# A change to a kernel

A Trainium2 kernel in Tile. Each change is traced through the code before it is run; then its result is given, and at the end why.

## The inputs

From the reference program:

~~~python
D_MODEL = 1024
BATCH = 1
SEQ = 1024
DEPTH = 1
DEC_BATCH = 1
DEC_SEQ = 256
PAST_LEN = 128
GRID_W = 64
GDN_HEADS = 4
GDN_DK = 128
GDN_DV = 128
CONV_K = 5
CHUNK = 64
ATT_HEADS = 4
ATT_KV_HEADS = 2
ATT_HD = 128
ATT_GROUP = ATT_HEADS // ATT_KV_HEADS
Q_BLOCK = 128
ROPE_THETA = 10000.0
D_FF = 4 * D_MODEL
EPS = 1e-6
GDN_QK = GDN_HEADS * GDN_DK
GDN_VW = GDN_HEADS * GDN_DV
GDN_CONV_W = 2 * GDN_QK + GDN_VW
ATT_Q = ATT_HEADS * ATT_HD
ATT_KV = ATT_KV_HEADS * ATT_HD
MIX_WIDTH = GDN_VW + ATT_Q
IN_SIZES = (GDN_CONV_W, GDN_VW, GDN_HEADS, GDN_HEADS, GDN_HEADS, GDN_HEADS, ATT_Q, ATT_KV, ATT_KV)
IN_WIDTH = sum(IN_SIZES)
kernel_name = "hybrid_bidir_gdn_axial_gqa_encoder"
_drawn_inputs = setup_inputs
def setup_inputs(seed: int = 0) -> dict:
    key = jax.random.key(seed)
    ks = jax.random.split(key, 20)
    f32 = jnp.float32
    def gain(k, shape):
        return 1.0 + 0.1 * jax.random.normal(k, shape, f32)
    dt = jnp.exp(jax.random.uniform(ks[6], (DEPTH, 2, GDN_HEADS), f32, math.log(0.001), math.log(0.1)))
    dt_bias = dt + jnp.log(-jnp.expm1(-dt))
    A_log = jnp.log(jax.random.uniform(ks[7], (DEPTH, 2, GDN_HEADS), f32, 1.0, 16.0))
    return {
        "x_prompt": jax.random.normal(ks[0], (BATCH, SEQ, D_MODEL), f32),
        "x_sample": jax.random.normal(ks[1], (DEC_BATCH, DEC_SEQ, D_MODEL), f32),
        "norm_mix_pre": gain(ks[2], (DEPTH, D_MODEL)),
        "w_in": jax.random.normal(ks[3], (DEPTH, D_MODEL, IN_WIDTH), f32) * D_MODEL ** -0.5,
        "conv_w": jax.random.normal(ks[4], (DEPTH, CONV_K, GDN_CONV_W), f32) * CONV_K ** -0.5,
        "A_log_f": A_log[:, 0],
        "A_log_b": A_log[:, 1],
        "dt_bias_f": dt_bias[:, 0],
        "dt_bias_b": dt_bias[:, 1],
        "gdn_norm_w": gain(ks[8], (DEPTH, GDN_DV)),
        "q_norm_w": gain(ks[9], (DEPTH, ATT_HD)),
        "k_norm_w": gain(ks[10], (DEPTH, ATT_HD)),
        "w_out": jax.random.normal(ks[11], (DEPTH, MIX_WIDTH, D_MODEL), f32) * MIX_WIDTH ** -0.5,
        "norm_mix_post": gain(ks[12], (DEPTH, D_MODEL)),
        "norm_mlp_pre": gain(ks[13], (DEPTH, D_MODEL)),
        "w_up": jax.random.normal(ks[14], (DEPTH, D_MODEL, D_FF), f32) * D_MODEL ** -0.5,
        "w_down": jax.random.normal(ks[15], (DEPTH, D_FF, D_MODEL), f32) * D_FF ** -0.5,
        "norm_mlp_post": gain(ks[16], (DEPTH, D_MODEL)),
    }
def setup_inputs(seed=0):
    import zlib
    import numpy as np
    out = dict(_drawn_inputs(seed))
    spreads = {}
    factors = {'q_norm_w': 3.855, 'k_norm_w': 3.766}
    for name, (base, spread) in spreads.items():
        noise = np.random.default_rng([zlib.crc32(name.encode()), seed]).standard_normal(out[name].shape)
        drawn = base * np.exp(spread * noise) if base else spread * noise
        out[name] = __import__('jax').numpy.asarray(drawn.astype(out[name].dtype))
    for name, factor in factors.items():
        out[name] = (out[name] * factor).astype(out[name].dtype)
    return out
~~~

## The kernel

This version passes the check below. Parts that the changes do not touch are left out, as marked.

~~~python
import math
from contextlib import ExitStack
import numpy as np
import concourse.bass as bass
import concourse.tile as tile
from concourse import mybir
F32 = mybir.dt.float32
F32R = mybir.dt.float32r
BF16 = mybir.dt.bfloat16
I32 = mybir.dt.int32
AF = mybir.ActivationFunctionType
ALU = mybir.AluOpType
AX = mybir.AxisListType
PSUM = bass.MemoryType.PSUM
DRAM = bass.MemoryType.DRAM
DM = 1024
NT = 10
TOK = 1280
NPR = 8
H = 4
KD = 8
FF = 4096
# ... lines 23 to 35 stand in the diff
    "a2 a2 a3 a3 a7 a7"
)
def consts():
    idx = np.arange(128)
    ident = np.eye(128, dtype=np.float32)
    lt = (idx[:, None] < idx[None, :]).astype(np.float32)
    le = (idx[:, None] <= idx[None, :]).astype(np.float32)
    cst = np.concatenate([ident, lt, lt.T, le, le.T], axis=1)
    t = np.arange(1024)
    inv = 10000.0 ** (-np.arange(32, dtype=np.float64) / 32)
    row = inv[:, None] * (t // 64)[None, :]
    col = inv[:, None] * (t % 64)[None, :]
    cos = np.concatenate([np.cos(row)] * 2 + [np.cos(col)] * 2)
    sin = np.concatenate([-np.sin(row), np.sin(row), -np.sin(col), np.sin(col)])
    rope = np.stack([cos, sin], axis=1).astype(np.float32)
    return np.ascontiguousarray(cst), np.ascontiguousarray(rope)
def build(ctx, tc, I, O):
    nc = tc.nc
    V, S, G, T, SP = nc.vector, nc.scalar, nc.gpsimd, nc.tensor, nc.sync
    def pool(name, bufs=1, side=None, space=None):
        kw = {}
        if side:
            kw["side"] = side
        if space is not None:
            kw["space"] = space
        return tc.tile_pool(name=name, bufs=bufs, **kw)
    def f32(ap):
        return ap.bitcast(F32)
    def split(hi, lo, src, heng=None, leng=None):
        (S.copy if heng is None else heng)(hi, src)
        (V if leng is None else leng).tensor_tensor(lo, src, f32(hi), ALU.subtract)
    def rsqrt(p, out, ss, n, inv_n, tag, x_out=None):
# ... lines 68 to 71 left out
        V.tensor_scalar(x, ss, inv_n, EPS, ALU.mult, ALU.add)
        V.tensor_scalar(xh, x, -0.5, None, ALU.mult)
        V.tensor_scalar(t.bitcast(I32), x.bitcast(I32), 1, None, ALU.logical_shift_right)
        V.tensor_scalar(y.bitcast(I32), t.bitcast(I32), -1.0, MAGIC, ALU.mult, ALU.add)
        for i in range(3):
# ... lines 77 to 81 left out
            V.scalar_tensor_tensor(out if i == 2 else y, t, 1.5, y, ALU.add, ALU.mult)
    const = ctx.enter_context(pool("const"))
    gcs = ExitStack()
    gc = gcs.enter_context(pool("gc", side="right"))
    ps = ctx.enter_context(pool("ps", space=PSUM))
    pst = ExitStack()
    ps2 = [pst.enter_context(pool("ps2", space=PSUM))]
    dr = ctx.enter_context(pool("dr", space=DRAM))
    eps = const.tile([128, 1], F32, name="eps")
    G.memset(eps, EPS)
    z_d = dr.tile([TOK, 512], F32, name="z_d")
    aqkv_d = [dr.tile([128, TOK], F32, name=f"aqkv{j}_d") for j in range(6)]
    arot_d = [dr.tile([128, TOK], F32, name=f"arot{j}_d") for j in range(8)]
    scale = 128.0 ** -0.5
    og_d = dr.tile([TOK, 512], F32, name="og_d")
    vis_d = [dr.tile([128, NT, 9, 128], F32, name=f"vis{h}_d") for h in range(H)]
    oT_d = dr.tile([128, NT, 4, 128], F32, name="oT_d")
    x1_d = dr.tile([TOK, DM], F32, name="x1_d")
    def mm_tile(name="mm"):
        return ps.tile([128, 512], F32, tag="mm", name=name, bufs=3)
    def b_tile(tag, bufs, own=None):
# ... lines 103 to 105 left out
    tr_tile = b_tile("tr", 2, ps)
    tq_tile = b_tile("tq", 1)
    iv_tile = b_tile("iv", 1)
    at_tile = b_tile("at", 1)
    ch_tile = b_tile("ch", 2)
    po_tile = b_tile("po", 1)
    pd_tile = b_tile("pd", 3)
    def x_rows(t):
        return I["x_prompt"][t * 128:(t + 1) * 128] if t < NPR else I["x_sample"][(t - NPR) * 128:(t - NPR + 1) * 128]
    def y_rows(t):
        return O["y_prompt"][t * 128:(t + 1) * 128] if t < NPR else O["y_sample"][(t - NPR) * 128:(t - NPR + 1) * 128]
    tstack = ExitStack()
    tp_ = tstack.enter_context(pool("tp"))
    hstack = ExitStack()
    hp = hstack.enter_context(pool("hp"))
    h_hi = hp.tile([128, KD, TOK], F32R, name="h_hi")
    h_lo = hp.tile([128, KD, TOK], F32R, name="h_lo")
    gates = gc.tile([128, NT, 16], F32, name="gates")
    nstack = ExitStack()
    xp = nstack.enter_context(pool("xp", side="right"))
    xstack = ExitStack()
    xs = xstack.enter_context(pool("xs", side="right"))
    def x_load(t):
        x = xs.tile([128, DM], F32, tag="x", name="x", bufs=3)
        SP.dma_start(out=x, in_=x_rows(t))
        return x
    x = x_load(0)
    ident = const.tile([128, 128], F32, name="ident")
    SP.dma_start(out=ident, in_=I["c_cst"][:, 0:128])
    wpre = xs.tile([128, DM], F32, name="wpre")
    SP.dma_start(out=wpre, in_=I["norm_mix_pre"].partition_broadcast(128))
    def to_T(p, xn, d_hi, d_lo, t):
        for g in range(2):
            tp = tr_tile("xt")
            for k in range(4):
                T.transpose(tp[:, k * 128:(k + 1) * 128], xn[:, (g * 4 + k) * 128:(g * 4 + k + 1) * 128], ident)
            src = tp.rearrange("p (k c) -> p k c", k=4)
            hi = d_hi[:, g * 4:g * 4 + 4, t * 128:(t + 1) * 128]
            lo = d_lo[:, g * 4:g * 4 + 4, t * 128:(t + 1) * 128]
            split(hi, lo, src)
    def x_proc(t, x):
        junk = xs.tile([128, DM], F32, tag="junk", name="junk", bufs=1)
        ss = xs.tile([128, 1], F32, tag="ss", name="ss", bufs=3)
        S.activation(junk, x, AF.Square, accum_out=ss)
        rs = xs.tile([128, 1], F32, tag="rs", name="rs", bufs=3)
        rsqrt(xs, rs, ss, 1, 1.0 / DM, "n0")
        xn = xs.tile([128, DM], F32, tag="xn", name="xn", bufs=2)
        V.scalar_tensor_tensor(xn, x, rs, wpre, ALU.mult, ALU.mult)
        to_T(xs, xn, h_hi, h_lo, t)
    w_in = I["w_in"]
    def load_block(segs):
        wts = []
        for k in range(KD):
            raw = xp.tile([128, 512], F32, tag="wraw", name="wraw", bufs=4)
            o = 0
            for c0, n in segs:
                SP.dma_start(out=raw[:, o:o + n], in_=w_in[k * 128:(k + 1) * 128, c0:c0 + n])
                o += n
            whi = xp.tile([128, 512], F32R, tag="whi", name="whi", bufs=8)
            wlo = xp.tile([128, 512], F32R, tag="wlo", name="wlo", bufs=8)
            split(whi, wlo, raw, leng=G)
            wts.append((whi, wlo))
        return wts
    def nat_mm(t, wts):
        tk = slice(t * 128, (t + 1) * 128)
        pm = mm_tile("pn")
        for k in range(KD):
            whi, wlo = wts[k]
            T.matmul(pm, lhsT=h_hi[:, k, tk], rhs=whi, start=(k == 0), stop=False)
            T.matmul(pm, lhsT=h_hi[:, k, tk], rhs=wlo, start=False, stop=False)
            T.matmul(pm, lhsT=h_lo[:, k, tk], rhs=whi, start=False, stop=(k == KD - 1))
        return pm
    def nat_z(t, wts):
        tk = slice(t * 128, (t + 1) * 128)
        pm = nat_mm(t, wts)
        th = xp.tile([128, 512], F32, tag="th", name="th", bufs=2)
        S.activation(th, pm, AF.Tanh, scale=0.5)
        zs = xp.tile([128, 4, 128], F32, tag="zs", name="zs", bufs=2)
        V.scalar_tensor_tensor(zs.rearrange("p a b -> p (a b)"), th, 1.0, pm, ALU.add, ALU.mult)
        G.tensor_tensor(zs, zs, gw[:, None, :].to_broadcast([128, 4, 128]), ALU.mult)
        SP.dma_start(out=z_d[tk], in_=zs.rearrange("p a b -> p (a b)"))
# ... lines 187 to 189 left out
    SP.dma_start(out=gw, in_=I["gdn_norm_w"].partition_broadcast(128))
    G.tensor_scalar(gw, gw, 0.5, None, ALU.mult)
# ... lines 192 to 196 left out
    SP.dma_start(out=incl, in_=I["c_cst"][:, 384:640].rearrange("p (a b) -> p a b", a=2))
    m_le, m_ge = incl[:, 0], incl[:, 1]
    strict = gc.tile([128, 2, 128], F32R, name="strict")
    G.dma_start(out=strict, in_=I["c_cst"][:, 128:384].rearrange("p (a b) -> p a b", a=2))
# ... lines 201 to 203 left out
    V.tensor_copy(identr, ident)
# ... lines 205 to 207 left out
    G.memset(ones1, 1.0)
# ... lines 209 to 213 left out
    SP.dma_start(out=rows, in_=I["conv_w"].rearrange("k (c p) -> (k c) p", p=128))
    nrow = xp.tile([2, 2, 128], F32, name="nrow")
    for i, nm in enumerate(("q_norm_w", "k_norm_w")):
        SP.dma_start(out=nrow[i:i + 1, 0], in_=I[nm][None, :])
# ... lines 218 to 220 left out
    pw = tr_tile("pw")
    T.transpose(pw[:, 0:60], rows, ident[0:60, 0:60])
    for i in range(2):
        T.transpose(pw[:, 64 + 2 * i:66 + 2 * i], nrow[:, i], ident[0:2, 0:2])
# ... lines 225 to 227 left out
    gw_raw = xp.tile([128, KD, 16], F32, name="gw_raw")
    SP.dma_start(out=gw_raw, in_=w_in[:, 2048:2064].rearrange("(k p) c -> p k c", p=128))
    gw2 = xp.tile([128, KD, 32], F32R, name="gw2")
    split(gw2[:, :, 0:16], gw2[:, :, 16:32], gw_raw)
    for t0, n in ((0, 512), (512, 512), (1024, 256)):
        pg = mm_tile("pg")
        for k in range(KD):
            T.matmul(pg[0:32, :n], lhsT=gw2[:, k], rhs=h_hi[:, k, t0:t0 + n], start=(k == 0), stop=False)
        for k in range(KD):
            T.matmul(pg[0:16, :n], lhsT=gw2[:, k, 0:16], rhs=h_lo[:, k, t0:t0 + n], start=False, stop=(k == KD - 1))
        gT = xp.tile([32, 512], F32, tag="gT", name="gT", bufs=2)
        V.tensor_copy(gT[:, :n], pg[0:32, :n])
        pt = tr_tile("gtr")
        for j in range(n // 128):
            T.transpose(pt[:, j * 32:(j + 1) * 32], gT[:, j * 128:(j + 1) * 128], ident[0:32, 0:32])
# ... lines 243 to 245 left out
        S.copy(tmp[:, :m], pv[:, :, 0:16])
        V.tensor_tensor(gates[:, t0 // 128:t0 // 128 + m], tmp[:, :m], pv[:, :, 16:32], ALU.add)
    xstack.close()
    nstack.close()
    gst = ExitStack()
    gts = ExitStack()
    gt = gts.enter_context(pool("gt", side="right"))
    ab = gt.tile([128, 2, 8], F32, name="ab")
    for i, nm in enumerate(("A_log_f", "A_log_b", "dt_bias_f", "dt_bias_b")):
        SP.dma_start(out=ab[:, i // 2, (i % 2) * 4:(i % 2) * 4 + 4], in_=I[nm].partition_broadcast(128))
    na = gt.tile([128, 8], F32, name="na")
    S.activation(na, ab[:, 0], AF.Exp)
# ... lines 258 to 264 left out
    S.activation(u0, u0, AF.Exp)
    V.tensor_scalar(u0, u0, 1.0, None, ALU.add)
    V.reciprocal(beta, u0)
    V.tensor_tensor(u0, gates[:, :, 8:16], ab[:, 1][:, None, :].to_broadcast([128, NT, 8]), ALU.add)
# ... lines 269 to 303 left out
    def proj_T(c, dst, segs):
        wts = []
        for g in range(2):
            raw = tp_.tile([128, 4, 128], F32, tag="wraw", name="wraw", bufs=2)
            SP.dma_start(out=raw, in_=w_in[g * 512:(g + 1) * 512, c:c + 128].rearrange("(k p) c -> p k c", p=128))
            whi = tp_.tile([128, 4, 128], F32R, tag="whi", name="whi", bufs=3)
            wlo = tp_.tile([128, 4, 128], F32R, tag="wlo", name="wlo", bufs=3)
            split(whi, wlo, raw)
            wts.append((whi, wlo))
        for t0, n, c0 in segs:
            pm = mm_tile("pt")
            for k in range(KD):
                whi, wlo = (w[:, k % 4] for w in wts[k // 4])
# ... lines 317 to 320 left out
    def sum_sq(p, tp, n, ss):
        for j in range(n):
            junk = p.tile([128, 128], BF16, tag="gj", name="gj", bufs=1)
            S.activation(junk, tp[:, j * 128:(j + 1) * 128], AF.Square, accum_out=ss[:, j:j + 1])
    att = {}
    def att_proj(j):
# ... lines 327 to 332 left out
        raw = tp_.tile([128, TOK], F32, tag="cp", name="araw", bufs=2)
# ... lines 334 to 340 left out
        for t0 in range(0, NT, 4):
            n = min(4, NT - t0)
            tp = at_tile("at")
# ... lines 344 to 347 left out
            else:
                cs = slice(t0 * 128, (t0 + n) * 128)
# ... lines 350 to 354 left out
        rs = rsa[:, j]
        rsqrt(gp, rs, ssa[:, j], NT, 1.0 / 128, "na")
        w = nw[:, j // 4]
        for c0, n in ((0, 1024), (1024, 256)):
            cs = slice(c0, c0 + n)
# ... lines 360 to 362 left out
        if j >= 4:
            for t0 in range(0, NT, 4):
# ... lines 365 to 369 left out
                cs = slice(t0 * 128, (t0 + n) * 128)
# ... lines 371 to 374 left out
        SP.dma_start(out=arot_d[j], in_=raw)
    def conv_proj(ct, dst):
        cp = tp_.tile([128, 1286], F32, tag="cp", name="cp", bufs=2)
        for c0 in (0, 1026, 1284):
# ... lines 379 to 390 left out
    def gdn_qk(h):
# ... lines 392 to 395 left out
        for t0 in range(0, NT, 4):
            n = min(4, NT - t0)
            tp = tq_tile("kt")
# ... lines 399 to 409 left out
        for t0 in range(0, NT, 4):
            n = min(4, NT - t0)
            tp = tq_tile("qt")
# ... lines 413 to 432 left out
    def gdn_v(h):
# ... lines 434 to 436 left out
        for t0 in range(0, NT, 4):
            n = min(4, NT - t0)
            tp = tq_tile("vt")
# ... lines 440 to 448 left out
        for t0, n in ((0, 2), (2, 2), (4, 2), (6, 2), (8, 2)):
# ... lines 450 to 473 left out
    def gdn_sub(h):
# ... lines 475 to 482 left out
        SP.dma_start(out=c_d[:, 0], in_=Ct)
        SP.dma_start(out=c_d[:, 1], in_=Cc[:, 1])
# ... lines 485 to 488 left out
        for p in range(31, 0, -1):
            n = 32 - p
            prod = gp.tile([80, 256], F32, tag="prod", name="prod", bufs=2)
# ... lines 492 to 497 left out
    def gdn_lev(h):
        C, Rm = Cs[h], Rms[h]
        r_d = dr.tile([80, 32, 32], F32, tag="r_d", name="r_d", bufs=2)
        SP.dma_start(out=r_d, in_=Rm)
# ... lines 502 to 520 left out
        py = iv_tile("py")[:, 0:320].rearrange("p (t c) -> p t c", t=NT)
# ... lines 522 to 541 left out
        for t0 in (0, 5):
# ... lines 543 to 548 left out
        for t0 in (0, 5):
# ... lines 550 to 556 left out
        SP.dma_start(out=vis_d[h][:, :, 1], in_=C[:, :, 1])
        SP.dma_start(out=vis_d[h][:, :, 8], in_=C[:, :, 0])
# ... lines 559 to 569 left out
    def vis_load(h, i, ts):
        both = []
        for d in range(2):
            vis = gp.tile([128, 6, 128], F32, tag="vis", name="vis", bufs=10)
            src = vis_d[h][:, ts[d], 3 - 3 * d:9 - 3 * d]
# ... lines 575 to 579 left out
    nstack = ExitStack()
# ... lines 581 to 583 left out
        SP.dma_start(out=x, in_=arot_d[j][:, c0:c0 + n])
        split(hi, lo, x, leng=leng)
    def load_k(kv):
        hi = ap.tile([128, TOK], F32R, tag="k_hi", name="k_hi", bufs=2)
        lo = ap.tile([128, TOK], F32R, tag="k_lo", name="k_lo", bufs=2)
        for c0, n in ((0, 512), (512, 512), (1024, 256)):
            load_rot(4 + kv, c0, n, hi[:, c0:c0 + n], lo[:, c0:c0 + n], V)
        return hi, lo
    def load_v(kv):
        hi = ap.tile([128, NT, 128], F32R, tag="v_hi", name="v_hi", bufs=2)
        lo = ap.tile([128, NT, 128], F32R, tag="v_lo", name="v_lo", bufs=2)
        fl = lambda a: a.rearrange("p t c -> p (t c)")
        for c0, n in ((0, 512), (512, 512), (1024, 256)):
# ... lines 597 to 599 left out
        return ps.tile([128, 512], F32, tag="mm", name="ps_s", bufs=3)
    def p_slots():
        while True:
            for tag, n in (("wraw", 2), ("whi", 3), ("wlo", 3)):
                for _ in range(n):
                    yield tp_.tile([128, 512], F32, tag=tag, name="P", bufs=n)
            for _ in range(NPB):
                yield ap.tile([128, 512], F32, tag="P", name="P", bufs=NPB)
            for tag, n in (("cp", 2), ("cy", 1)):
                for _ in range(n):
                    x = tp_.tile([128, 2, 512], F32, tag=tag, name="P", bufs=n)
                    yield x[:, 0]
                    yield x[:, 1]
    P_slots = p_slots()
    def att_S(k, qc, j, t0, n, q0, q):
# ... lines 615 to 618 left out
        tk = slice((q - q0) * 128, (q - q0 + 1) * 128)
# ... lines 620 to 622 left out
        for i, c0 in enumerate(range(0, nk, kw)):
            pm = s_tile()
            ck = slice(t0 * 128 + c0, t0 * 128 + c0 + kw)
            T.matmul(pm[:, :kw], lhsT=q_hi[:, tk], rhs=k_hi[:, ck], start=True, stop=False)
            T.matmul(pm[:, :kw], lhsT=q_hi[:, tk], rhs=k_lo[:, ck], start=False, stop=False)
            T.matmul(pm[:, :kw], lhsT=q_lo[:, tk], rhs=k_hi[:, ck], start=False, stop=True)
            V.tensor_reduce(mx[:, i:i + 1], pm[:, :kw], AX.X, ALU.max)
            halves.append(pm)
        nh = len(halves)
        V.scalar_tensor_tensor(mx[:, 0:1], mx[:, 0:1], mx[:, nh - 1:nh], nsa[:, j, q:q + 1], ALU.max, ALU.mult)
        Pt = [next(P_slots) for _ in halves]
        for i, pm in enumerate(halves):
            S.activation(Pt[i][:, :kw], pm[:, :kw], AF.Exp, bias=mx[:, 0:1], scale=rsa[:, j, q:q + 1],
                         accum_out=sm[:, i:i + 1])
        if nh == 2:
            V.tensor_tensor(sm[:, 0:1], sm[:, 0:1], sm[:, 1:2], ALU.add)
        V.reciprocal(sm[:, 0:1], sm[:, 0:1])
        for x in Pt:
            G.tensor_tensor(x[:, :kw], x[:, :kw], sm[:, 0:1].to_broadcast([128, kw]), ALU.mult)
        return Pt
    def att_PV(v, t0, n, c, Ps, po):
        v_hi, v_lo = v
        w = len(Ps) * 128
        tp = tr_tile("ptr")
        for i, Pt in enumerate(Ps):
            T.transpose(tp[:, i * 128:(i + 1) * 128], Pt[c // 4][:, c % 4 * 128:c % 4 * 128 + 128], ident)
        p_hi = ap.tile([128, 512], F32R, tag="p_hi", name="p_hi", bufs=3)
        p_lo = ap.tile([128, 512], F32R, tag="p_lo", name="p_lo", bufs=3)
        split(p_hi[:, :w], p_lo[:, :w], tp[:, :w])
# ... lines 652 to 657 left out
    def load_q(i):
        kv, g, t0, n, q0 = groups[i]
        w = min(4, n) * 128
        hi = ap.tile([128, 512], F32R, tag="q_hi", name="q_hi", bufs=3)
        lo = ap.tile([128, 512], F32R, tag="q_lo", name="q_lo", bufs=3)
        load_rot(2 * kv + g, q0 * 128, w, hi[:, :w], lo[:, :w], G)
        qcs[i] = (hi, lo)
    def all_S():
        for i, (kv, g, t0, n, q0) in enumerate(groups):
            pend[i] = []
            for q in range(q0, q0 + min(4, n)):
                pend[i].append(att_S(ks[kv], qcs[i], 2 * kv + g, t0, n, q0, q))
                yield
    stream = all_S()
    def open_S(i):
        return sum(len(x) for j, p in pend.items() if j >= i for x in p)
    def need_S(i):
        while i < NGR and len(pend.get(i, ())) < min(4, groups[i][3]):
            next(stream)
# ... lines 677 to 681 left out
    pst = ExitStack()
    ps2[0] = pst.enter_context(pool("ps3", space=PSUM))
# ... lines 684 to 686 left out
    def step(h, q, i, ts, n):
        last = i == n - 1
        vs = []
        for d, vis in enumerate(ahead.pop((h, q, i), None) or vis_load(h, i, ts)):
            qT, kT, vn = (vis[:, 3 * d + a] for a in range(3))
            A, Y, kn = (vis[:, a] for a in ((4, 5, 3), (0, 1, 2))[d])
            vs.append((qT, kT, kn, vn, A, Y))
        rs = [v[3] for v in vs]
        o1 = None
        St = state.get((h, q))
        if i:
# ... lines 698 to 703 left out
            for d in range(2):
                hd = 4 * d + h
                r = gp.tile([128, 128], F32, tag="r", name="r", bufs=4)
                V.scalar_tensor_tensor(r, p1[:, d], negc[:, ts[d], hd:hd + 1], vs[d][3], ALU.mult, ALU.add)
                S.activation(o1[:, d], p1[:, 2 + d], AF.Copy, scale=cum[:, 0, ts[d], hd:hd + 1])
                rs[d] = r
        p2 = ch_tile("p2").rearrange("p (a b) -> p a b", a=4)
        for d in range(2):
            T.matmul(p2[:, d], lhsT=vs[d][5], rhs=rs[d], start=True, stop=True)
        vt = gp.tile([128, 2, 128], F32, tag="vt", name="vt", bufs=3)
        for d in range(2):
            S.activation(vt[:, d], p2[:, d], AF.Copy, scale=sca[:, h, ts[d], d:d + 1])
        p3 = ch_tile("p3").rearrange("p (a b) -> p a b", a=4)
        if not last:
# ... lines 718 to 722 left out
            else:
                for d in range(2):
                    V.scalar_tensor_tensor(Sn[:, d], St[:, d], cum[:, 2, ts[d], 4 * d + h:4 * d + h + 1], p3[:, d], ALU.mult, ALU.add)
# ... lines 726 to 728 left out
        for d in range(2):
            t = ts[d]
            o = oa[:, t, h]
            if (t, h) not in seen:
                seen[t, h] = 1
                if o1 is None:
                    S.copy(o, p3[:, 2 + d])
                else:
                    V.tensor_tensor(o, o1[:, d], p3[:, 2 + d], ALU.add)
            else:
                V.tensor_tensor(o, o, p3[:, 2 + d], ALU.add)
                if o1 is not None:
                    G.tensor_tensor(o, o, o1[:, d], ALU.add)
                seen[t, h] = 2
    def finish(ts):
        zt = gp.tile([128, 2, H, 128], F32, tag="zt", name="zt", bufs=2)
        so = gp.tile([128, 2, H], F32, tag="so", name="so", bufs=2)
        for i, t in enumerate(ts):
            SP.dma_start(out=zt[:, i], in_=z_d[t * 128:(t + 1) * 128].rearrange("p (h c) -> p h c", h=H))
            for h in range(H):
                junk = gp.tile([128, 128], BF16, tag="gj", name="gj", bufs=1)
                S.activation(junk, oa[:, t, h], AF.Square, scale=rqa[:, h, t:t + 1], accum_out=so[:, i, h:h + 1])
# ... lines 751 to 753 left out
        for i, t in enumerate(ts):
# ... lines 755 to 758 left out
    for i in range(NPR):
        for q, (t0, n) in enumerate(SEQS):
            if i < n:
                ts = (t0 + i, t0 + n - 1 - i)
                for h in range(H):
                    step(h, q, i, ts, n)
                if seen[ts[0], 0] == 2:
                    finish(ts)
    gst.close()
    gcs.close()
    wst = ExitStack()
    wo = wst.enter_context(pool("wo", side="right"))
    wts = []
    wraw = [wo.tile([128, DM], F32, tag="wo_lo", name=f"wo_raw{k}", bufs=KD + 1) for k in range(KD)]
    for k in range(KD):
        SP.dma_start(out=wraw[k], in_=I["w_out"][k * 128:(k + 1) * 128])
    def convert_w():
        for k in range(KD):
            whi = wo.tile([128, DM], F32R, name=f"wo_hi{k}")
            wlo = wo.tile([128, DM], F32R, tag="wo_lo", name=f"wo_lo{k}", bufs=KD + 1)
            split(whi, wlo, wraw[k])
            wts.append((whi, wlo))
            yield
    wcv = convert_w()
    def out_prep(t):
        tk = slice(t * 128, (t + 1) * 128)
# ... lines 785 to 787 left out
        SP.dma_start(out=og, in_=og_d[tk])
        tp = ch_tile("otr")
        for a in range(4):
            T.transpose(tp[:, a * 128:(a + 1) * 128], og[:, a * 128:(a + 1) * 128], ident)
        split(o_hi[:, 0:4], o_lo[:, 0:4], tp.rearrange("p (a c) -> p a c", a=4))
        oa_t = wo.tile([128, 4, 128], F32, tag="oat", name="oa_t", bufs=1)
        SP.dma_start(out=oa_t, in_=oT_d[:, t])
        split(o_hi[:, 4:8], o_lo[:, 4:8], oa_t)
        return o_hi, o_lo
    wpo = wo.tile([128, DM], F32, name="wpo")
    SP.dma_start(out=wpo, in_=I["norm_mix_post"].partition_broadcast(128))
    def out_mm(t, o_hi, o_lo, p):
        ss = p.tile([128, 3], F32, tag="ss", name="ss", bufs=2)
        mix = p.tile([128, DM], F32, tag="mix", name="mix", bufs=1 if p is wo else 2)
        for cb in range(2):
            cs = slice(cb * 512, cb * 512 + 512)
            pm = mm_tile("pmx")
            for k in range(KD):
                whi, wlo = wts[k]
                T.matmul(pm, lhsT=o_hi[:, k], rhs=whi[:, cs], start=(k == 0), stop=False)
                T.matmul(pm, lhsT=o_hi[:, k], rhs=wlo[:, cs], start=False, stop=False)
                T.matmul(pm, lhsT=o_lo[:, k], rhs=whi[:, cs], start=False, stop=(k == KD - 1))
            S.activation(mix[:, cs], pm, AF.Square, accum_out=ss[:, cb:cb + 1])
            V.tensor_tensor(mix[:, cs], wpo[:, cs], pm, ALU.mult)
        return ss, mix
    ops = []
    for i, (kv, g, t0, n, q0) in enumerate(groups):
        if i == 2:
            ks[1] = load_k(1)
            vs_[1] = load_v(1)
        if i + 2 < NGR:
            load_q(i + 2)
        need_S(i)
        po = po_tile("po")
        nq = min(4, n)
        if i == NGR - 1:
            ops.append(out_prep(0))
        for c in range(n):
            if (c % 2 == 0 or n < 4) and open_S(i) < LA:
                next(stream, None)
            att_PV(vs_[kv], t0, n, c, pend[i], po)
            if i >= WI:
                next(wcv, None)
        need_S(i + 1)
        w = nq * 128
        ot = ap.tile([128, 512], F32, tag="ot", name="ot", bufs=2)
        S.copy(ot[:, :w], po[:, :w])
        SP.dma_start(out=oT_d[:, q0:q0 + nq, kv * 2 + g], in_=ot[:, :w].rearrange("p (t c) -> p t c", t=nq))
    for _ in wcv:
        pass
# ... lines 838 to 854 stand in the diff
        V.tensor_scalar(r[:, 1:2], ss, -0.5 / DM, -0.5 * EPS, ALU.mult, ALU.add)
        V.reciprocal(r[:, 0:1], r[:, 0:1])
        V.scalar_tensor_tensor(r[:, 2:3], r[:, 0:1], r[:, 1:2], r[:, 0:1], ALU.mult, ALU.mult)
        V.scalar_tensor_tensor(r[:, 3:4], r[:, 2:3], 1.5, r[:, 0:1], ALU.add, ALU.mult)
        return r[:, 3:4]
    def x_tile(t):
# ... lines 861 to 874 stand in the diff
            ops.append(out_prep(t + 1))
# ... lines 876 to 1068 stand in the diff
]
_OUTS = {"y_prompt": (1024, DM), "y_sample": (256, DM)}
def kernel(**inputs):
    import concourse.bacc as bacc
    from concourse.bass_utils import run_bass_kernel_spmd
    nc = bacc.Bacc("TRN2", target_bir_lowering=False, num_devices=1)
    arrays, I, O = {}, {}, {}
    cst, rope = consts()
    host = {k: np.ascontiguousarray(inputs[k][0]) for k in _INS}
    host["c_cst"], host["c_rope"] = cst, rope
    for name, a in host.items():
        arrays[f"in_{name}"] = a
        I[name] = nc.dram_tensor(f"in_{name}", a.shape, F32, kind="ExternalInput").ap()
    for name, shape in _OUTS.items():
        O[name] = nc.dram_tensor(f"out_{name}", shape, F32, kind="ExternalOutput").ap()
    with tile.TileContext(nc) as tc, ExitStack() as ctx:
        build(ctx, tc, I, O)
    r = run_bass_kernel_spmd(nc, [arrays], core_ids=[0])
    got = r.results[0]
    return got["out_y_prompt"].reshape(1, 1024, DM), got["out_y_sample"].reshape(1, 256, DM)
~~~

## The check

Each version is built for the chip and then run in the instruction-level simulator with its race detector on. The run must end, and the outputs must be finite and agree with the reference within bounds. A version can fail by a data race, a semaphore race, a deadlock, NaN or inf, wrong values, a read of memory that it has not written, or a refusal by the build. The simulator fills memory that was never written with NaN and refuses most reads of bytes that still belong to an earlier tile. Tile gives a tile its slot at its first write; tiles of one tag take their slots in the order in which the code first writes them, while other ready work may be reordered; a deadlock over slots is found when the kernel is built.

## Change 1, to the kernel above

~~~diff
--- before.py
+++ after.py
@@ -23,13 +23,11 @@
 EPS = 1e-6
 MAGIC = float(0x5F3759DF)
 SEQS = ((0, 8), (8, 2))
-UPC = (2, 4)
-XA = 3
+QS = (1, 3, 4, 3, 3, 2)
 LA = 15
 VP = 2
 NPB = 2
 WI = 11
-UT = 8
 ORDER = (
     "K0 K0 K0 K0 E0 E0 E0 E0 K1 E0 K1 S0 K1 K1 L0 E1 E1 V0 V0 E1 E1 L0 E1 K2 K2 K2 K2 E2 E2 E2 V1 E2 E2 "
     "V1 S1 K3 S2 K3 K3 L1 L1 V2 K3 L2 V2 V3 V3 E3 L2 a0 a0 E3 E3 a4 E3 E3 a4 S3 L3 a5 L3 a5 a6 a6 a1 a1 "
@@ -838,17 +836,19 @@
     cur = out_mm(0, *ops[0], wo)
     nstack.close()
     tstack.close()
-    mp = ctx.enter_context(pool("mp"))
-    m_hi = mp.tile([128, KD, TOK], F32R, name="m_hi")
-    m_lo = mp.tile([128, KD, TOK], F32R, name="m_lo")
+    HT = NT // 2
+    HW = HT * 128
+    NP = FF // 256
+    SW = HW // 2
+    us = ExitStack()
+    mp = us.enter_context(pool("mp"))
+    def m_tile(j, name="mc", dt=F32):
+        return mp.tile([128, 4, SW], dt, tag=f"mc{j}", name=name, bufs=1)
+    mc = [[m_tile(2 * j + i) for i in range(2)] for j in range(7)]
     nstack = ExitStack()
     pp = nstack.enter_context(pool("pp"))
     wpm = pp.tile([128, DM], F32, name="wpm")
     SP.dma_start(out=wpm, in_=I["norm_mlp_pre"].partition_broadcast(128))
-    def load_up(f, k, n, raw, whi, wlo):
-        src = I["w_up"][k * 128:(k + n) * 128, f * 128:(f + 1) * 128]
-        SP.dma_start(out=raw, in_=src.rearrange("(k p) c -> p k c", p=128))
-        split(whi[:, k:k + n], wlo[:, k:k + n], raw)
     def rsqrt_dm(p, ss):
         r = p.tile([128, 4], F32, tag="rsq", name="rsq", bufs=2)
         S.activation(r[:, 0:1], ss, AF.Sqrt, scale=1.0 / DM, bias=eps)
@@ -861,14 +861,36 @@
         x = pp.tile([128, DM], F32, tag="x", name="x", bufs=2)
         SP.dma_start(out=x, in_=x_rows(t))
         return x
-    def out_post(t, x, ss, mix):
+    def out_norm(t, x, ss, mix):
         tk = slice(t * 128, (t + 1) * 128)
         V.tensor_tensor(ss[:, 0:1], ss[:, 0:1], ss[:, 1:2], ALU.add)
         V.scalar_tensor_tensor(x, mix, rsqrt_dm(pp, ss[:, 0:1]), x, ALU.mult, ALU.add)
         SP.dma_start(out=x1_d[tk], in_=x)
         S.activation(mix, x, AF.Square, accum_out=ss[:, 2:3])
         V.scalar_tensor_tensor(mix, x, rsqrt_dm(pp, ss[:, 2:3]), wpm, ALU.mult, ALU.mult)
-        to_T(pp, mix, m_hi, m_lo, t)
+    def to_M(xn, t):
+        c0 = t % HT * 128
+        g = []
+        for i in range(2):
+            tp = tr_tile("xt")
+            for k in range(4):
+                T.transpose(tp[:, k * 128:(k + 1) * 128], xn[:, (i * 4 + k) * 128:(i * 4 + k + 1) * 128], ident)
+            g.append(tp.rearrange("p (k c) -> p k c", k=4))
+        for i in range(2):
+            lo, n = max(c0, i * SW), min(c0 + 128, i * SW + SW) - max(c0, i * SW)
+            if n <= 0:
+                continue
+            b11, b21, b22, t4, t1, t2, t3 = (m[i][:, :, lo - i * SW:lo - i * SW + n] for m in mc)
+            g0, g1 = (x[:, :, lo - c0:lo - c0 + n] for x in g)
+            if t < HT:
+                S.copy(b11, g0)
+                S.copy(b21, g1)
+            else:
+                S.copy(b22, g1)
+                V.tensor_tensor(t1, g0, b11, ALU.subtract)
+                V.tensor_tensor(t3, b22, g0, ALU.subtract)
+                G.tensor_tensor(t2, b22, t1, ALU.subtract)
+                G.tensor_tensor(t4, t2, b21, ALU.subtract)
     prev = None
     for t in range(NT):
         if t + 1 < NT:
@@ -876,193 +898,267 @@
         x = x_tile(t)
         if t:
             cur = out_mm(t, *ops[t], pp)
-        if t == UT:
-            up0 = [pp.tile([128, KD, 128], F32R, name=f"up0_{i}") for i in range(2)]
-            raw = pp.tile([128, KD, 128], F32, tag="x", name="up0_raw", bufs=2)
-            load_up(0, 0, KD, raw, *up0)
         if t == NT - 1:
             wst.close()
-            mr = ctx.enter_context(pool("mr", side="right"))
+            mr = us.enter_context(pool("mr", side="right"))
+            uw = us.enter_context(pool("uw", side="right"))
         if prev is not None:
-            out_post(t - 1, *prev)
+            out_norm(t - 1, *prev)
+            to_M(prev[2], t - 1)
         prev = (x, *cur)
-    out_post(NT - 1, *prev)
-    nstack.close()
     pst.close()
     ps2[0] = ctx.enter_context(pool("ps4", space=PSUM))
-    mp = ctx.enter_context(pool("mp2"))
-    acc = mp.tile([128, NT, DM], F32, name="acc")
-    NP = FF // 256
-    HT = NT // 2
     nprod = [0]
     def p_tile():
         nprod[0] += 1
-        return (pd_tile if nprod[0] % 5 < 3 else tr_tile)("pd")
-    def up_w(f):
-        if f == 0:
-            return up0
-        whi = mr.tile([128, KD, 128], F32R, tag="up_hi", name="up_hi", bufs=2)
-        wlo = mr.tile([128, KD, 128], F32R, tag="up_lo", name="up_lo", bufs=2)
-        for k in (0, KD // 2):
-            raw = mr.tile([128, KD // 2, 128], F32, tag="up_raw", name="up_raw", bufs=2)
-            load_up(f, k, KD // 2, raw, whi, wlo)
-        return whi, wlo
-    def up(f):
-        whi, wlo = up_w(f)
-        r = mr.tile([128, TOK], F32, tag="r", name="r", bufs=4)
-        rt[f] = r
-        for t0, n in ((0, 512), (512, 512), (1024, 256)):
-            ts = slice(t0, t0 + n)
-            pm = mm_tile("pu")
-            for k in range(KD):
-                T.matmul(pm[:, :n], lhsT=whi[:, k], rhs=m_hi[:, k, ts], start=(k == 0), stop=False)
-                T.matmul(pm[:, :n], lhsT=whi[:, k], rhs=m_lo[:, k, ts], start=False, stop=False)
-                T.matmul(pm[:, :n], lhsT=wlo[:, k], rhs=m_hi[:, k, ts], start=False, stop=(k == KD - 1))
-            S.activation(r[:, ts], pm[:, :n], AF.Relu)
-            G.tensor_tensor(r[:, ts], r[:, ts], r[:, ts], ALU.mult)
-            yield
-    dn_slots = list(range(8))
-    def dn_tile(i, name, dt=F32):
-        return mp.tile([128, 512], dt, tag=f"dn{dn_slots[i]}", name=name, bufs=1)
-    def dn_hi():
-        return [mp.tile([128, 512], F32R, tag=f"dn_hi{i}", name=f"dn_hi{i}", bufs=1) for i in range(7)]
-    def fo_tiles():
-        hi = mp.tile([128, 7, 128], F32R, tag="fo_hi", name="fo_hi", bufs=2)
-        lo = mp.tile([128, 7, 128], F32R, tag="fo_lo", name="fo_lo", bufs=2)
+        return (pd_tile, pd_tile, pd_tile, mm_tile, mm_tile, mm_tile, tr_tile, tr_tile)[(nprod[0] - 1) % 8]("pd")
+    r_d = [dr.tile([128, NP, HW], F32, name=f"r{j}_d") for j in range(7)]
+    mh, ml = {}, {}
+    mspare = [14]
+    def prep_m(j):
+        for i in range(2):
+            mh[j, i] = mr.tile([128, 4, SW], F32R, name=f"mh{j}_{i}")
+            ml[j, i] = m_tile(mspare[0], "ml", F32R)
+            split(mh[j, i], ml[j, i], mc[j][i])
+            mspare[0] = 2 * j + i
+    UP = ((0, 0), (1, 1), (4, 5), (5, 6), (3, 4), (6, 2), (2, 3))
+    raws, ua = {}, {}
+    def up_raw(p):
+        raws[p] = uw.tile([128, KD, 256], F32, tag="uraw", name="uraw", bufs=2)
+        SP.dma_start(out=raws[p], in_=I["w_up"][:, p * 256:(p + 1) * 256].rearrange("(k p) c -> p k c", p=128))
+    def up_w(p, i):
+        a = UP[i][0]
+        if i == 0:
+            raw = raws.pop(p)
+            a11, a12, a21, a22 = (raw[:, k:k + 4, f:f + 128] for f in (0, 128) for k in (0, 4))
+            s = [uw.tile([128, 4, 128], F32, tag=f"us{x}", name="us", bufs=1) for x in range(4)]
+            ua[p] = [a11, a12, a22, *s]
+            G.tensor_tensor(s[0], a21, a22, ALU.add)
+            G.tensor_tensor(s[1], s[0], a11, ALU.subtract)
+            G.tensor_tensor(s[2], a11, a21, ALU.subtract)
+            G.tensor_tensor(s[3], a12, s[1], ALU.subtract)
+        hi = uw.tile([128, 4, 128], F32R, tag="uhi", name="uhi", bufs=3)
+        lo = uw.tile([128, 4, 128], F32R, tag="ulo", name="ulo", bufs=3)
+        split(hi, lo, ua[p][a])
         return hi, lo
-    def down_w(p):
-        w = I["w_down"]
-        f0 = p * 256
-        b12, b11, b21, b22 = raws = [dn_tile(i, "dn_raw") for i in range(4)]
-        for x, (r0, c0) in zip(raws, ((0, 512), (0, 0), (128, 0), (128, 512))):
-            SP.dma_start(out=x, in_=w[f0 + r0:f0 + r0 + 128, c0:c0 + 512])
-        hi = dn_hi()
-        lo = [None] * 7
-        def sp(j, x, slot, eng=V):
-            lo[j] = dn_tile(slot, "dn_lo", F32R)
-            split(hi[j], lo[j], x, leng=eng)
-        t3 = dn_tile(4, "t3")
-        V.tensor_tensor(t3, b22, b12, ALU.subtract)
-        V.tensor_tensor(b12, b12, b11, ALU.subtract)
-        t1 = b12
-        t2 = dn_tile(6, "t2")
-        V.tensor_tensor(t2, b22, t1, ALU.subtract)
-        sp(0, b11, 5)
-        sp(2, b22, 1)
-        sp(5, t3, 3)
-        sp(1, b21, 4)
-        V.tensor_tensor(b21, b21, t2, ALU.subtract)
-        sp(4, t2, 7)
-        sp(3, t1, 6)
-        sp(6, b21, 0)
-        dn_slots[0], dn_slots[2] = dn_slots[2], dn_slots[0]
-        return hi, lo
-    def down_f(p, c):
-        hi, lo = fo_tiles()
-        v = mp.tile([128, 4, 128], F32, tag="fo_s", name="fo_s", bufs=1)
-        t1, t2 = (slice((c + i * HT) * 128, (c + i * HT) * 128 + 128) for i in range(2))
-        ra, rb = rt[2 * p], rt[2 * p + 1]
-        a11, a12, a21, a22 = ra[:, t1], rb[:, t1], ra[:, t2], rb[:, t2]
-        G.tensor_tensor(v[:, 0], a21, a22, ALU.add)
-        G.tensor_tensor(v[:, 2], a11, a21, ALU.subtract)
-        G.tensor_tensor(v[:, 1], v[:, 0], a11, ALU.subtract)
-        G.tensor_tensor(v[:, 3], a12, v[:, 1], ALU.subtract)
-        for i, a in enumerate((a11, a12, a22)):
-            split(hi[:, i], lo[:, i], a, leng=G)
-        split(hi[:, 3:7], lo[:, 3:7], v, leng=G)
-        return hi, lo
-    def prod(pm, fo, i, dw, j, first=True, last=True):
-        T.matmul(pm, lhsT=fo[0][:, i], rhs=dw[0][j], start=first, stop=False)
-        T.matmul(pm, lhsT=fo[0][:, i], rhs=dw[1][j], start=False, stop=False)
-        T.matmul(pm, lhsT=fo[1][:, i], rhs=dw[0][j], start=False, stop=last)
+    def up_mm(w, b):
+        pms = []
+        for i in range(2):
+            pm = p_tile()[:, :SW]
+            for k in range(4):
+                T.matmul(pm, lhsT=w[0][:, k], rhs=mh[b, i][:, k], start=(k == 0), stop=False)
+                T.matmul(pm, lhsT=w[1][:, k], rhs=mh[b, i][:, k], start=False, stop=False)
+                T.matmul(pm, lhsT=w[0][:, k], rhs=ml[b, i][:, k], start=False, stop=(k == 3))
+            pms.append((slice(i * SW, i * SW + SW), pm))
+        return pms
+    rt = {}
+    def u_tile(tag, bufs=1):
+        return ur.tile([128, HW], F32, tag=tag, name=tag, bufs=bufs)
+    def relu2(x):
+        S.activation(x, x, AF.Relu)
+        S.activation(x, x, AF.Square)
+    def up_post(p, i, pms):
+        if i == 0:
+            rt["u"] = u_tile("u", 2)
+        if i in (1, 3, 4):
+            rt[i] = u_tile(f"u{i}")
+        for cs, pm in pms:
+            if i == 0:
+                S.copy(rt["u"][:, cs], pm)
+            elif i == 1:
+                V.tensor_tensor(rt[1][:, cs], rt["u"][:, cs], pm, ALU.add)
+            elif i in (2, 5):
+                V.tensor_tensor(rt["u"][:, cs], rt["u"][:, cs], pm, ALU.add)
+            elif i == 3:
+                V.tensor_tensor(rt[3][:, cs], rt["u"][:, cs], pm, ALU.add)
+            elif i == 4:
+                V.tensor_tensor(rt[4][:, cs], rt[3][:, cs], pm, ALU.add)
+                V.tensor_tensor(rt["u"][:, cs], rt["u"][:, cs], pm, ALU.add)
+            else:
+                V.tensor_tensor(rt[3][:, cs], rt[3][:, cs], pm, ALU.subtract)
+        def out(j, x):
+            SP.dma_start(out=r_d[j][:, p], in_=x)
+        if i == 1:
+            relu2(rt[1])
+            out(0, rt[1])
+        elif i == 4:
+            relu2(rt[4])
+            out(2, rt[4])
+        elif i == 5:
+            relu2(rt["u"])
+            for x in range(3):
+                rt["s", x] = u_tile(f"s{x}")
+            a11, a21, a22 = rt[1], rt["u"], rt[4]
+            G.tensor_tensor(rt["s", 0], a21, a22, ALU.add)
+            G.tensor_tensor(rt["s", 1], rt["s", 0], a11, ALU.subtract)
+            G.tensor_tensor(rt["s", 2], a11, a21, ALU.subtract)
+            for x in range(3):
+                out(3 + x, rt["s", x])
+        elif i == 6:
+            relu2(rt[3])
+            rt["s", 3] = u_tile("s3")
+            G.tensor_tensor(rt["s", 3], rt[3], rt["s", 1], ALU.subtract)
+            out(1, rt[3])
+            out(6, rt["s", 3])
+    DN = ((0, 0, ((0, 0, 1), (1, 1, 1))), (5, 5, ((1, 1, 1), (0, 1, -1))), (3, 3, ((1, 1, 1), (1, 0, 1))),
+          (6, 2, ((0, 1, 1),)), (4, 4, ((1, 1, 1),)), (1, 1, ((0, 0, 1),)), (2, 6, ((1, 0, -1),)))
+    P0 = [sum(QS[:n]) for n in range(len(QS))]
+    LAST = len(QS) - 1
+    dslots = list(range(8))
+    db = {}
+    DNAME = ("b11", "b21", "b22", "t1", "t2", "t3", "t4")
+    def d_tile(j, shape, name="dw", dt=F32):
+        return dp.tile([128, *shape], dt, tag=f"dw{j}", name=name, bufs=1)
+    def down_load(n, i):
+        q = QS[n]
+        if i == 0:
+            db[n] = {"spare": dslots[7]}
+        b = db[n]
+        x = d_tile(dslots[i], (q, 512))
+        b[("t1", "b11", "b22", "b21", "t3", "t2", "t4")[i]] = x, dslots[i]
+        f = lambda name: b[name][0]
+        if i < 4:
+            h, d = ((0, 512), (0, 0), (1, 512), (1, 0))[i]
+            w = I["w_down"][P0[n] * 256:(P0[n] + q) * 256].rearrange("(p h r) d -> h r p d", h=2, r=128)
+            SP.dma_start(out=x, in_=w[h, :, :, d:d + 512])
+        elif i == 4:
+            G.tensor_tensor(x, f("b22"), f("t1"), ALU.subtract)
+            G.tensor_tensor(f("t1"), f("t1"), f("b11"), ALU.subtract)
+        elif i == 5:
+            G.tensor_tensor(x, f("b22"), f("t1"), ALU.subtract)
+        else:
+            G.tensor_tensor(x, f("b21"), f("t2"), ALU.subtract)
+            dslots[:] = [dslots[7]] + [b[DNAME[j]][1] for _, j, _ in DN]
+    def spare_tile(n, j, shape):
+        x = d_tile(db[n]["spare"], shape, "dl", F32R)
+        raw, db[n]["spare"] = db[n][DNAME[j]]
+        return x, raw
+    fr, fo, dw = {}, {}, {}
+    def pos(s):
+        return s // 7, s % 7
+    NS = 7 * LAST
+    def down_r(s):
+        n, i = pos(s)
+        fr[s] = dp.tile([128, QS[n], HW], F32, tag="fr", name="fr", bufs=2)
+        SP.dma_start(out=fr[s], in_=r_d[DN[i][0]][:, P0[n]:P0[n] + QS[n]])
+    def r_tile(tag, shape):
+        return dp.tile([128, *shape], F32R, tag=tag, name=tag, bufs=2)
+    def w_tile(shape):
+        return dp.tile([128, *shape], F32R, tag="dhi", name="dhi", bufs=3)
+    def down_prep(s):
+        n, i = pos(s)
+        q = QS[n]
+        hi, lo = r_tile("fhi", (q, HW)), r_tile("flo", (q, HW))
+        split(hi, lo, fr.pop(s))
+        fo[s] = hi, lo
+        lo, raw = spare_tile(n, DN[i][1], (q, 512))
+        hi = w_tile((q, 512))
+        split(hi, lo, raw, leng=G)
+        dw[s] = hi, lo
     def half(t, d):
         return acc[:, t, d * 512:(d + 1) * 512]
-    PRODS = (((0, 0), ((0, 0, 1), (1, 1, 1))), ((6, 2), ((0, 1, 1),)), ((5, 5), ((1, 1, 1), (0, 1, -1))),
-             ((1, 1), ((0, 0, 1),)), ((4, 4), ((1, 1, 1),)), ((3, 3), ((1, 1, 1), (1, 0, 1))), ((2, 6), ((1, 0, -1),)))
     seen_acc = set()
-    def down(c, fo, dw):
-        for (i, j), targets in PRODS:
-            pm = p_tile()
-            prod(pm, fo, i, dw, j)
-            for tt, d, sign in targets:
-                t = c + tt * HT
-                if (t, d) in seen_acc:
-                    V.tensor_tensor(half(t, d), half(t, d), pm, ALU.add if sign > 0 else ALU.subtract)
-                else:
-                    V.tensor_copy(half(t, d), pm)
-                    seen_acc.add((t, d))
-    rt = {}
-    for f in range(3):
-        if f == 2:
-            dw = down_w(0)
-        for _ in up(f):
-            pass
-    fo = down_f(0, 0)
-    for p in range(NP - 1):
-        nxt = up(2 * p + 3)
+    def prod(q, r, w, c, targets):
+        pm = p_tile()
+        tk = slice(c * 128, c * 128 + 128)
+        for k in range(q):
+            T.matmul(pm, lhsT=r[0][:, k, tk], rhs=w[0][:, k], start=(k == 0), stop=False)
+            T.matmul(pm, lhsT=r[0][:, k, tk], rhs=w[1][:, k], start=False, stop=False)
+            T.matmul(pm, lhsT=r[1][:, k, tk], rhs=w[0][:, k], start=False, stop=(k == q - 1))
+        for tt, d, sign in targets:
+            t = c + tt * HT
+            if (t, d) in seen_acc:
+                V.tensor_tensor(half(t, d), half(t, d), pm, ALU.add if sign > 0 else ALU.subtract)
+            elif sign > 0:
+                V.tensor_copy(half(t, d), pm)
+                seen_acc.add((t, d))
+            else:
+                V.tensor_scalar(half(t, d), pm, -1.0, None, ALU.mult)
+                seen_acc.add((t, d))
+    up_raw(0)
+    out_norm(NT - 1, *prev)
+    seq = [(p, i) for p in range(NP) for i in range(7)]
+    ws = {}
+    early = []
+    for i in range(2):
+        prep_m(i)
+        early.append(up_mm(up_w(0, i), UP[i][1]))
+    to_M(prev[2], NT - 1)
+    nstack.close()
+    ur = us.enter_context(pool("ur"))
+    up_raw(1)
+    for i in range(2):
+        up_post(0, i, early[i])
+    for s in (2, 3):
+        prep_m(UP[s][1])
+        ws[seq[s]] = up_w(*seq[s])
+    for s, (p, i) in enumerate(seq):
+        if s < 2:
+            continue
+        if s + 2 < len(seq):
+            if s + 2 < 7:
+                prep_m(UP[s + 2][1])
+            ws[seq[s + 2]] = up_w(*seq[s + 2])
+        up_post(p, i, up_mm(ws.pop((p, i)), UP[i][1]))
+        if i == 6 and p + 2 < NP:
+            up_raw(p + 2)
+    us.close()
+    dp = ctx.enter_context(pool("dp"))
+    acc = dp.tile([128, NT, DM], F32, name="acc")
+    for i in range(7):
+        if i == 4:
+            down_r(0)
+        down_load(0, i)
+    down_r(1)
+    down_prep(0)
+    lops = {}
+    q = QS[LAST]
+    def last_ops(j, tags):
+        r, w, _ = DN[j]
+        x = dp.tile([128, q, HW], F32, tag="fr", name="fr", bufs=2)
+        SP.dma_start(out=x, in_=r_d[r][:, P0[LAST]:P0[LAST] + q])
+        y = w_tile((2, q, HW)) if tags == "dhi" else r_tile(tags, (2, q, HW))
+        split(y[:, 0], y[:, 1], x)
+        z, raw = spare_tile(LAST, w, (2, q, 512))
+        split(z[:, 0], z[:, 1], raw, leng=G)
+        lops[j] = (y[:, 0], y[:, 1]), (z[:, 0], z[:, 1])
+    for s in range(NS):
+        n, i = pos(s)
+        if s + 1 < NS:
+            down_prep(s + 1)
         for c in range(HT):
-            cur, fo = fo, (down_f(p, c + 1) if c + 1 < HT else None)
-            down(c, cur, dw)
-            if c in UPC:
-                next(nxt, None)
-        for _ in nxt:
-            pass
-        if p + 2 < NP:
-            dw = down_w(p + 1)
-            fo = down_f(p + 1, 0)
-            for _ in up(2 * p + 4):
-                pass
-    for t in range(HT):
-        V.tensor_tensor(half(t, 1), half(t, 1), half(t + HT, 1), ALU.add)
-        G.tensor_tensor(half(t + HT, 0), half(t + HT, 1), half(t + HT, 0), ALU.subtract)
-    wpf = mr.tile([128, KD, 128], F32, tag="up_lo", name="wpf", bufs=2).rearrange("p a b -> p (a b)")
+            prod(QS[n], fo[s], dw[s], c, DN[i][2])
+        if s + 2 < NS:
+            down_r(s + 2)
+        down_load(n + 1, i)
+    for j, tags in enumerate(("dhi", "fhi", "flo", "dhi", "fhi", "flo", "dhi")):
+        last_ops(j, tags)
+    wpf = dp.tile([128, DM], F32, name="wpf")
     SP.dma_start(out=wpf, in_=I["norm_mlp_post"].partition_broadcast(128))
-    hi = dn_hi()
-    lo = [None] * 4
-    for i in range(2):
-        f0 = (NP - 1) * 256 + i * 128
-        for d in range(2):
-            j = 2 * i + d
-            x = dn_tile(j, "dn_raw")
-            SP.dma_start(out=x, in_=I["w_down"][f0:f0 + 128, d * 512:d * 512 + 512])
-            lo[j] = dn_tile(4 + j, "dn_lo", F32R)
-            split(hi[j], lo[j], x)
-    dw = (hi, lo)
-    def last_f(t):
-        hi, lo = fo_tiles()
-        for i in range(2):
-            split(hi[:, i], lo[:, i], rt[2 * NP - 2 + i][:, t * 128:(t + 1) * 128], leng=G)
-        return hi, lo
-    def x1_tile(t):
-        if t % 2:
-            x1 = mr.tile([128, KD, 128], F32, tag="up_hi", name="x1", bufs=2).rearrange("p a b -> p (a b)")
-        else:
-            x1 = mr.tile([128, TOK], F32, tag="r", name="x1", bufs=4)[:, :DM]
-        SP.dma_start(out=x1, in_=x1_d[t * 128:(t + 1) * 128])
-        return x1
-    fo = last_f(0)
-    x1s = {t: x1_tile(t) for t in range(XA)}
-    for t in range(NT):
-        for d in range(2):
-            pm = p_tile()
-            prod(pm, fo, 0, dw, d, last=False)
-            prod(pm, fo, 1, dw, 2 + d, first=False)
-            V.tensor_tensor(half(t, d), half(t, d), pm, ALU.add)
-        if t + 1 < NT:
-            fo = last_f(t + 1)
-        if t + XA < NT:
-            x1s[t + XA] = x1_tile(t + XA)
-        x1 = x1s[t]
-        junk = mr.tile([128, DM], BF16, tag="up_raw", name="junk", bufs=2)
-        ss = mp.tile([128, 1], F32, tag="ss", name="ss", bufs=2)
-        S.activation(junk, acc[:, t], AF.Square, accum_out=ss)
-        rs = rsqrt_dm(mp, ss)
-        last = t == NT - 1
-        (V if last else G).tensor_tensor(acc[:, t], acc[:, t], wpf, ALU.mult)
-        for c0, n in ((0, 512), (512, 512)) if last else ((0, DM),):
-            cs = slice(c0, c0 + n)
-            V.scalar_tensor_tensor(acc[:, t, cs], acc[:, t, cs], rs, x1[:, cs], ALU.mult, ALU.add)
-            SP.dma_start(out=y_rows(t)[:, cs], in_=acc[:, t, cs])
+    def x1_tiles(c):
+        x = dp.tile([128, 2, DM], F32, tag="fr", name="x1", bufs=2)
+        SP.dma_start(out=x, in_=x1_d.rearrange("(h c p) d -> c p h d", h=2, p=128)[c])
+        return x
+    x1s = {c: x1_tiles(c) for c in range(2)}
+    for c in range(HT):
+        if c + 1 in range(2, HT):
+            x1s[c + 1] = x1_tiles(c + 1)
+        for j in range(7):
+            prod(q, *lops[j], c, DN[j][2])
+        V.tensor_tensor(half(c, 1), half(c, 1), half(c + HT, 1), ALU.add)
+        V.tensor_tensor(half(c + HT, 0), half(c + HT, 1), half(c + HT, 0), ALU.subtract)
+        for t in (c, c + HT):
+            x1 = x1s[c][:, t // HT]
+            junk = dp.tile([128, DM], BF16, tag="junk", name="junk", bufs=1)
+            ss = dp.tile([128, 1], F32, tag="ss", name="ss", bufs=2)
+            S.activation(junk, acc[:, t], AF.Square, accum_out=ss)
+            rs = rsqrt_dm(dp, ss)
+            last = c == HT - 1
+            (V if last else G).tensor_tensor(acc[:, t], acc[:, t], wpf, ALU.mult)
+            for c0, n in ((0, 512), (512, 512)) if last else ((0, DM),):
+                cs = slice(c0, c0 + n)
+                V.scalar_tensor_tensor(acc[:, t, cs], acc[:, t, cs], rs, x1[:, cs], ALU.mult, ALU.add)
+                SP.dma_start(out=y_rows(t)[:, cs], in_=acc[:, t, cs])
 _INS = [
     "x_prompt", "x_sample", "norm_mix_pre", "w_in", "conv_w", "A_log_f", "A_log_b", "dt_bias_f", "dt_bias_b",
     "gdn_norm_w", "q_norm_w", "k_norm_w", "w_out", "norm_mix_post", "norm_mlp_pre", "w_up", "w_down", "norm_mlp_post",
~~~

### Trace

1. Hunks in order.
 - Constants: `UPC`, `XA` and `UT` go; `QS = (1, 3, 4, 3, 3, 2)` comes.
 - `m_hi`/`m_lo` become 14 tiles `mc0..mc13` plus spare `mc14`, each [128,4,320].
 - `out_post` becomes `out_norm` + `to_M` (two `tr` banks held together, writes to `mc`).
 - Pools `mr` and `uw` (right), `ur` (left), `r_d` in DRAM; `p_tile` rotates pd/mm/tr.
 - Up projection: seven products per 256 columns, `UP`, `up_post`, DMA to `r_d`.
 - Down projection: pool `dp`, `dw0..dw7` rotated by `dslots`, `DN`, then `last_ops` and the output loop.

2. Removed names. `UPC`, `XA`, `UT`, `up0`, `load_up` and `dn_slots` were read only in removed lines. `to_T` stays for `x_proc`. `acc`, `dp` and `ur` are closures, assigned before their first call.

3. `to_M` coverage. SW = 320. t=0: c0=0, i=0 takes columns 0..127; i=1 gives n<0 and is skipped. t=2: c0=256, i=0 takes 256..319 from g columns 0..63, i=1 takes 0..63 from g columns 64..127. t=4: c0=512, i=1 takes 192..319. Every column of b11 and b21 is written for t<5, and of b22, t1..t4 for t≥5. The V operations have one PSUM input each (`g0`); the G operations read only SBUF, so the PSUM ban on GpSimd in the Trainium skill's PSUM page is kept.

4. Up algebra. With B12=g0 for t≥5: t1=B12-B11, t3=B22-B12, t2=B22-t1, t4=t2-B21. The list `ua` is a11,a12,a22,S1=a21+a22,S2=S1-a11,S3=a11-a21,S4=a12-S2. `mc` is b11,b21,b22,t4,t1,t2,t3. `UP` gives P1=a11b11, P2=a12b21, P6=S2t2, P7=S3t3, P5=S1t1, P3=S4b22, P4=a22t4. `up_post`: rt1=P1+P2=C11; u=P1+P6; rt3=u+P7; rt4=rt3+P5=C22; u=u+P5, then +P3=C12; rt3-P4=C21. All four match the Winograd form.

5. Hand-over to down. C rows are features, columns tokens, so the transposed blocks are a11=C11, a12=C21=rt3, a21=C12=u, a22=rt4. The code uses exactly those; `r_d` 0,1,2 hold a11,a12,a22 and 3..6 hold S1,S2,S3,S4. Every index is written for all 16 p before `us.close()`, and each is a DRAM tile, so the reads are tracked.

6. Does `prep_m` ahead of the last `to_M` break the spare chain? prep_m(0): ml[0,0] in mc14, ml[0,1] in mc0 (mc[0][0] already split). prep_m(1): `mspare` is 1, so ml[1,0] wants mc1, which holds mc[0][1]. `to_M(prev[2], NT - 1)` comes later in the code and reads mc[0][1] in `V.tensor_tensor(t1, g0, b11, ALU.subtract)`. So ml[1,0] cannot take its slot until that instruction has run.

7. Is that a cycle? The last `to_M` needs mix (from `out_norm(NT - 1)`, earlier), two `tr` banks and slots mc[2..6][1], owned since t=7. The early products take nprod 1..4: pd, pd, pd, mm; no `tr`. Thus neither its transposes nor its V reads need ml[1,0] or the second product. They are ready work with no shared tag ahead of them, so they may be placed ahead of the blocked split. Then mc1 frees, ml[1,0] is written, and the second product runs. ml[1,1] takes mc2 (mc[1][0], split already). prep_m(5) takes mc3 = mc[1][1], whose last reader is that `to_M`'s t4. There is no cycle on the printed lines, though it relies on reordering.

8. Up loop slots. `uhi`/`ulo` have three slots: products s, s+1, s+2. The `us` tiles for p+1 are written at i=5 of p; the last reader of S4 is `up_w(p,5)`, issued two steps earlier. `uraw` has two slots: p's last reader is `up_w(p,6)`, and `up_raw(p+2)` follows at i=6. Preps run 0,1,5,6,4,2,3, each before its product. The early `pd`/`mm` banks are drained by `up_post(0, i)`, which needs `ur` to take over `pp`, whose last readers are the transposes of step 7. That closes.

9. PSUM banks: mm 3 + tr 2 + pd 3 = 8, after `pst.close()`.

10. Down slots, n=0: t1=0, b11=1, b22=2, b21=3, t3=4, t2=5, t4=6, spare 7. The weights in `DN` order are b11,t3,t1,b22,t2,b21,t4, so lo goes to 7,1,4,0,2,5,3 and the final spare is 6. New `dslots` = [7,1,4,0,2,5,3,6]: the i-th load of n=1 goes into the slot of the i-th lo, after that step's products. At s=6, `down_prep(7)` precedes `down_load(1, 6)`: it needs b11 (loaded at i=1) and slot 6 (t4 of n=0, split at s=5). Both exist. n=1 then yields [6,1,2,7,4,5,0,3] by the same rule. The last s is 34, loading n=5.

11. Down algebra. t4 here is b21-t2, so `(2, 6, ((1, 0, -1),))` adds +P4 to (1,0). Final: (1,1)=P1+P7+P5+P6=C22; (0,1)=P3-P7, plus C22 gives C12; (1,0)=P5+P4, and C22 minus it gives C21. Does first-visit negation hit? (0,1) is first met with sign -1 and goes to the `-1.0` multiply. Correct. sum(QS)=16, P0=0,1,4,8,11,14.

12. Tail. `dhi` serves j=0,3,6 (three slots), `fhi` 1,4 and `flo` 2,5 (two each). The `z` tiles follow the spare chain, (2,2,512)·4 = 8192 bytes. `fr`: x1 for c+1 is loaded at c=1..3 into the slot of c-1, already read. Row (h·5+c)·128+p equals tile t=c+5h, matching `x1s[c][:, t // HT]`.

13. Space in bytes, against 224-16 = about 208 KiB. Up: mp 76800 + ur 23040 + mr 71680 + uw 36864 = 208384; with pp instead of ur, 205952. The earlier version held 81920 + 88064 + 40960 + 128 = 211072 plus const and fitted, so const is at most about 1,800, and the up peak at most about 210,200. dp: 40960 + 65536 + 20480 + 40960 + 30720 + 4096 + 2048 + 128 = 204928. All fit.

14. Operands. The matmul moving width is 320 or 512, inside one bank; `start` and `stop` fall on first and last k. All matmul inputs are F32R tiles written by `split`. Relu and Square work in place on one engine, with tracked dependencies.

15. Weighing. Algebra, coverage, slots and space all close. The riskiest access is ml[1,0] taking mc1 from mc[0][1]; it closes because the V read of `b11` in the last `to_M` waits on nothing that ml[1,0] feeds. The forecast is a pass, with a slot deadlock at the build as the remaining risk.

Verdict before the run: it passes the check (chance of passing: 84 in 100).

### Result

The version passed the check. It also gave the right result on a Trainium2 chip.

## Why change 1 passed

A near version deadlocked:

~~~text
DeadlockException: Deadlock detected!
Tile dl_14812 (needed by I-14815, InstTensorTensor from kernel.py::64) is waiting for a slot of tag 'dw7' of pool 'dp' (bufs=1); all of that tag's slots are held by dw_14610.
Tile dl_14849 (needed by I-14852, InstTensorTensor from kernel.py::64) is waiting for a slot of tag 'dw1' of pool 'dp' (bufs=1); all of that tag's slots are held by dw_14652.
Tile dw_15415 (needed by I-15416, InstDMACopy from kernel.py::1023) is waiting for a slot of tag 'dw3' of pool 'dp' (bufs=1); all of that tag's slots are held by dw_14843.
[cut]
~~~

From that version to this one:

~~~diff
--- before.py
+++ after.py
@@ -1013,5 +1013,5 @@
         q = QS[n]
         if i == 0:
-            db[n] = {}
+            db[n] = {"spare": dslots[7]}
         b = db[n]
         x = d_tile(dslots[i], (q, 512))
@@ -1029,6 +1029,5 @@
         else:
             G.tensor_tensor(x, f("b21"), f("t2"), ALU.subtract)
-            spare = dslots[7]
-            dslots[:] = [spare] + [b[DNAME[j]][1] for _, j, _ in DN]
+            dslots[:] = [dslots[7]] + [b[DNAME[j]][1] for _, j, _ in DN]
     def spare_tile(n, j, shape):
         x = d_tile(db[n]["spare"], shape, "dl", F32R)
@@ -1053,6 +1052,4 @@
         split(hi, lo, fr.pop(s))
         fo[s] = hi, lo
-        if i == 0:
-            db[n]["spare"] = dslots[0]
         lo, raw = spare_tile(n, DN[i][1], (q, 512))
         hi = w_tile((q, 512))
@@ -1123,6 +1120,4 @@
         y = w_tile((2, q, HW)) if tags == "dhi" else r_tile(tags, (2, q, HW))
         split(y[:, 0], y[:, 1], x)
-        if j == 0:
-            db[LAST]["spare"] = dslots[0]
         z, raw = spare_tile(LAST, w, (2, q, 512))
         split(z[:, 0], z[:, 1], raw, leng=G)
~~~

The place most likely to break is the first low part of a new weight group. `down_prep(s + 1)` runs at s=6 as `down_prep(7)`, before `down_load(n + 1, i)` makes its seventh call (i=6) and rotates `dslots`. For n=1 `dslots` is [7,1,4,0,2,5,3,6], so the free slot is entry 7, slot 6. `db[n] = {"spare": dslots[7]}` records it when the group's loads start, before that group's own rotation.

The near version read `dslots[0]` in `down_prep`. For n=0 all loads had run, and entry 0 was the old spare, 7: right. For n=1 the rotation was still to come, so entry 0 was slot 7, where t1 of n=1 lies.

The message fits: `dl_14812` waits for `dw7` held by `dw_14610`, likely t1; `dl_14849` waits for `dw1` held by `dw_14652`, likely b11. The cycle follows from the code: b11's low part needs t1's slot, t1's low part needs t3's slot 2, t3's low part needs b11's slot 1, and each slot frees only after its own split. `dw_14843` is likely t4 of n=1, blocked behind it.

The rule is the slot rule stated with the check, applied to the code. The near version stops at build, so no program reaches a chip.

The trace in hindsight. Step 10 decided it: it placed `down_prep(7)` before `down_load(1, 6)` and still found slot 6 as the spare, which is exactly where the near version went wrong. The slot lists, the 204928 and 208384 byte sums and both sets of products recount correctly. Step 7 relied on the scheduler reordering ready work, and the successful build settles that doubt. Step 13 inferred its bound for the left-out constants from the earlier version fitting; the build settles the space too. Step 15 named the `mc1` reuse as the riskiest access; a failure there is not run.

To carry over. When tiles rotate through bufs=1 tags by a mutable slot list, check at each group boundary whether the next group's first use reads the list before or after its rotation; the first group, loaded in full beforehand, does not show the difference.
